# A change to a kernel

A Trainium2 kernel in raw Bass. Each change is traced through the code before it is run; then its result is given, and at the end why.

## The inputs

From the reference program:

~~~python
D_MODEL = 2048
BATCH = 1
SEQ = 256
DEPTH = 1
EPS = 1e-6
CHUNK = 128
A_GROUPS = 8
A_WIDTH = 1024
A_GROUP_DIM = A_WIDTH // A_GROUPS
B_WIDTH = 1024
SHORT_CONV = 3
ATTN_HEADS = 8
ATTN_HEAD_DIM = 128
C_WIDTH = ATTN_HEADS * ATTN_HEAD_DIM
IDX_HEADS = 16
IDX_HEAD_DIM = 64
TOPK_MAX = 256
Q_BLOCK = 128
NUM_BUCKETS = 32
MAX_DISTANCE = 128
NEG_INF = -1e30
SECTION_SIZES = (
    A_WIDTH, A_WIDTH, A_WIDTH,
    B_WIDTH, B_WIDTH, B_WIDTH, B_WIDTH,
    C_WIDTH, C_WIDTH, C_WIDTH, C_WIDTH,
    IDX_HEADS * IDX_HEAD_DIM, IDX_HEAD_DIM, IDX_HEADS,
    D_MODEL, D_MODEL, D_MODEL,
)
IN_COLS = 18512
kernel_name = "hybrid_gated_sgu_shortconv_dsa"
_drawn_inputs = setup_inputs
def setup_inputs(seed: int = 0) -> dict:
    key = jax.random.key(seed)
    ks = jax.random.split(key, 14)
    f32 = jnp.float32
    nrm = lambda k, shape, s: jax.random.normal(k, shape, f32) * s
    return {
        "x": nrm(ks[0], (BATCH, SEQ, D_MODEL), 1.0),
        "norm_g": 1.0 + nrm(ks[1], (DEPTH, D_MODEL), 0.02),
        "w_in": nrm(ks[2], (DEPTH, D_MODEL, IN_COLS), D_MODEL ** -0.5),
        "a_ws": nrm(ks[3], (DEPTH, A_GROUPS, CHUNK, CHUNK), CHUNK ** -0.5),
        "a_b": 1.0 + nrm(ks[4], (DEPTH, A_GROUPS, CHUNK), 0.1),
        "b_conv": nrm(ks[5], (DEPTH, SHORT_CONV, B_WIDTH), SHORT_CONV ** -0.5),
        "p_a": nrm(ks[6], (DEPTH, A_WIDTH, D_MODEL), A_WIDTH ** -0.5),
        "p_b": nrm(ks[7], (DEPTH, B_WIDTH, D_MODEL), B_WIDTH ** -0.5),
        "p_c": nrm(ks[8], (DEPTH, C_WIDTH, D_MODEL), C_WIDTH ** -0.5),
        "w_o": nrm(ks[9], (DEPTH, D_MODEL, D_MODEL), D_MODEL ** -0.5),
        "rel_bias": nrm(ks[10], (NUM_BUCKETS, ATTN_HEADS), 0.5),
        "final_g": 1.0 + nrm(ks[11], (D_MODEL,), 0.02),
    }
def setup_inputs(seed=0):
    import zlib
    import numpy as np
    out = dict(_drawn_inputs(seed))
    spreads = {}
    factors = {'norm_g': 3.01, 'final_g': 8.444, 'a_b': 5.079, 'rel_bias': 4.338}
    for name, (base, spread) in spreads.items():
        noise = np.random.default_rng([zlib.crc32(name.encode()), seed]).standard_normal(out[name].shape)
        drawn = base * np.exp(spread * noise) if base else spread * noise
        out[name] = __import__('jax').numpy.asarray(drawn.astype(out[name].dtype))
    for name, factor in factors.items():
        out[name] = (out[name] * factor).astype(out[name].dtype)
    return out
~~~

## The kernel

This version passes the check below. Parts that the changes do not touch are left out, as marked.

~~~python
from contextlib import ExitStack
import concourse.bass as bass
from concourse import mybir
F32 = mybir.dt.float32
F32R = mybir.dt.float32r
ACT = mybir.ActivationFunctionType
ALU = mybir.AluOpType
AX_X = mybir.AxisListType.X
P = 128
SEQ = 256
D = 2048
T = SEQ // P
KD = D // P
WIDTH = 1024
KW = WIDTH // P
HEADS = 8
IDX_HEADS = 16
IDX_DIM = 64
TOPK = 64
BUCKETS = 32
MAX_DISTANCE = 128
TAPS = 3
TURN = 32
QUARTERS = P // TURN
SKEW = 3 * P
EPS = 1e-6
NEG = -1e30
TAKEN = -3e38
# ... lines 29 to 35 stand in the diff
SUB = KD // KS
SUBP = KW // KS
A_U, A_V, A_Z = 0, 1024, 2048
B_G, B_C, B_X, B_Z = 3072, 4096, 5120, 6144
# ... lines 40 to 48 stand in the diff
PHASE4 = [(B_X, 4)]
PHASE5 = [(A_Z, 2), (A_U, 4), (G_B + 2 * N, 2)]
PHASE6 = [(G_C, 4), (G_A, 4)]
PHASE7 = [(G_B, 2)]
SUB1 = 0
SUB2 = SUB1 + 5 * SUB
SUB3 = SUB2 + 8 * SUB
SUB4 = SUB3 + 2 * SUB
SUB5 = SUB4 + 4 * SUB
SUB6 = SUB5 + 8 * SUB
# ... lines 59 to 78 stand in the diff
    with ExitStack() as ctx:
        def sb(name, shape, dt=F32):
            return ctx.enter_context(nc.sbuf_tensor(name, shape, dt))
        def sem(name):
            return ctx.enter_context(nc.semaphore(name))
# ... lines 84 to 91 stand in the diff
        yh = sb("yh", [P, 3 * KW, SEQ], F32R)
        yl = sb("yl", [P, 3 * KW, SEQ], F32R)
        keep = sb("keep", [P, T, KEEP * N])
        ws_t = sb("ws_t", [P, KW, P])
        ident = sb("ident", [P, P])
        flip_s = sb("flip_s", [P, P])
        iw = sb("iw", [P, T, IDX_HEADS])
        ab_t = sb("ab_t", [P, KW])
        conv_t = sb("conv_t", [P, TAPS, KW])
        stats = sb("stats", [P, 48])
        psum = ctx.enter_context(nc.psum_tensor("psum", [P, 8, N], F32))
        acc = [psum[:, t] for t in range(T)]
        bank = [psum[:, 2 + i] for i in range(6)]
# ... lines 105 to 107 left out
        def chunk(buf, slot, t):
            return buf[:, t, bass.ds(slot * N, N)]
        def block(buf, slot, i):
            return buf[:, :, bass.ds(slot * N + i * P, P)]
        def blk(ap):
            return ap.rearrange("p (a c) -> p a c", c=P)
        def blocks(ap):
            return ap.rearrange("p t (j b) -> p t j b", b=TURN)
        def turned(ap):
            return ap.rearrange("p (t j b) -> p t j b", j=QUARTERS, b=TURN)
        def mirrored(ap):
            return turned(ap)[:, :, :, ::-1]
        def merged_pair(j, i):
            first = (GA + j) * N + 2 * i * P
            return keep[:, :, first:first + 2 * P].rearrange("p t (k c) -> p k t c", c=P)
        def x_start(k):
            j, i = k // KS, k % KS
            first = (KD if j == 0 else 0) + (i * START // KS if j < FINE else i * SEQ)
            return start_s[j][:, first:first + SEQ]
        def w_start(k):
            j, i = k // KS, k % KS
            if j < FINE:
                first = (KD if j == 0 else 0) + i * START // KS + SEQ
                return start_s[j][:, first:first + N]
# ... lines 132 to 139 stand in the diff
            return first + k, keep[:, :, slot * N + k * P:slot * N + (k + 2) * P].rearrange("p t (k c) -> p k t c", c=P)
        x_s = section(keep, 4, 4)
        squared = keep[:, 0, 8 * N:16 * N]
        start_all = early.rearrange("p t c -> p (t c)")
        start_s = [keep[:, 1, 8 * N:8 * N + KD + START]] + [start_all[:, (j - 1) * START:j * START] for j in range(1, SUB)]
        g_t = start_s[0][:, 0:KD]
# ... lines 146 to 148 left out
        onehot = early[0:BUCKETS, 0, 2560:2560 + SKEW]
        rel = early[0:BUCKETS, 0, 3072:3072 + HEADS]
        table = early[0:HEADS, 0, 3584:3584 + SKEW]
        ik_n = keep[:, :, 7 * N:7 * N + IDX_DIM]
        iw_n = keep[:, :, 7 * N + IDX_DIM:7 * N + IDX_DIM + IDX_HEADS]
        bias = keep[:, 0, 8 * N:12 * N].rearrange("p (h s) -> p h s", h=HEADS)
# ... lines 155 to 166 stand in the diff
        qk_t = blk(qk_x)
        logit = keep[:, 1, 14 * N:14 * N + 384]
        prob = keep[:, 1, 15 * N:15 * N + 384]
# ... lines 170 to 172 left out
        nmax, rowsum, rrow = stats[:, 16:18], stats[:, 18:20], stats[:, 20:22]
# ... lines 174 to 176 left out
        conv_y = early[:, 0, 3 * N + SEQ:4 * N]
# ... lines 178 to 181 left out
        x_o = section(keep, 2, 4)
        fg_all = keep[:, 0, 10 * N:14 * N]
# ... lines 184 to 190 stand in the diff
        raw_loaded = [sem(f"raw_loaded{s}") for s in range(RING)]
        high_split = sem("high_split")
        low_split = sem("low_split")
        first_high, first_low, first_x = sem("first_high"), sem("first_low"), sem("first_x")
        sub_used = sem("sub_used")
        tile0_done = sem("tile0_done")
# ... lines 197 to 209 stand in the diff
        silu_ready, gate_step = sem("silu_ready"), sem("gate_step")
        qk_turned, qk_landed, logit_done = sem("qk_turned"), sem("qk_landed"), sem("logit_done")
        soft_step, prob_ready, prob_turned, prob_landed = sem("soft_step"), sem("prob_ready"), sem("prob_turned"), sem("prob_landed")
        pv_done, yc_step = sem("pv_done"), sem("yc_step")
# ... lines 214 to 220 stand in the diff
        wsg_ready, mix_done, ya_ready = sem("wsg_ready"), sem("mix_done"), sem("ya_ready")
        yh_ready, yl_ready = sem("yh_ready"), sem("yl_ready")
# ... lines 223 to 227 left out
        xf_ready, inv_ready, stored = sem("xf_ready"), sem("inv_ready"), sem("stored")
# ... lines 229 to 233 left out
        def _(sp):
# ... lines 235 to 237 left out
            def load(n, slot, k0, weights, col, width=N, fresh=False):
                if not fresh:
                    sp.wait_ge(low_split, n - RING + 1)
                sp.dma_start(raw[:, slot, 0:KS * width].rearrange("p (k c) -> p k c", k=KS),
                             weights[:, k0:k0 + KS, bass.ds(col, width)]).then_inc(raw_loaded[slot], 16)
            for g in range(FINE):
                for k in range(KS):
                    there = slice(0 if g == k == 0 else KD + (KS * g + k) * START // KS, KD + (KS * g + k + 1) * START // KS)
                    base = 0 if g == 0 else KD + g * START
                    sp.dma_start(start_s[g][:, there.start - base:there.stop - base], started[:, there]).then_inc(start_loaded[KS * g + k], 16)
# ... lines 248 to 260 stand in the diff
                    for g in range(SUB):
                        load(first + SUB * c + g, (SUB1 + g) % RING, KS * g, w_in_v, col + N * c)
                first += SUB * count
            with sp.Fori(0, 4) as j:
# ... lines 265 to 278 left out
            for i in range(2):
                half = slice(i * WIDTH, (i + 1) * WIDTH)
                sp.wait_ge(y_ready[i], 2)
                sp.dma_start(out_v[:, 0, half], y_out[:, 0, half]).then_inc(stored, 16)
# ... lines 283 to 288 left out
        def _(pool):
# ... lines 290 to 301 left out
            pool.wait_ge(small_loaded, 16 * 6)
            pool.affine_select(out=ws_t[:], in_=ws_t[:], compare_op=ALU.is_ge, fill=0.0, base=0,
                               pattern=[[0, KW], [1, P]], channel_multiplier=-1).then_inc(ws_masked, 1)
            pool.wait_ge(table_ready, 1)
            pool.dma_start(table_dram, table).then_inc(table_stored, 16)
            pool.wait_ge(table_stored, 16)
            for i in range(QUARTERS):
                pool.dma_start(bias[i * TURN:(i + 1) * TURN],
                               bass.AP(table_dram.tensor, P - TURN - i * TURN, [[1, TURN], [SKEW, HEADS], [1, SEQ]])).then_inc(bias_loaded, 16)
            def spill(src, away, spilled):
                count = src.shape[1] // P
                for i in range(QUARTERS):
                    pool.dma_start(bass.AP(away.tensor, i * TURN, [[P, TURN], [TURN * P, count * QUARTERS], [1, TURN]]),
                                   src[i * TURN:(i + 1) * TURN].rearrange("a (j b) -> a j b", b=TURN)).then_inc(spilled, 16)
            def fetch(dst, away, landed):
                count = dst.shape[1] // P
                pool.dma_start(blk(dst), bass.AP(away.tensor, 0, [[P, P], [P * P, count], [1, P]])).then_inc(landed, 16)
            def spill_branch(src, away, spilled, t):
                count = src.shape[2] // P
                for i in range(QUARTERS):
                    pool.dma_start(bass.AP(away.tensor, t * KW * P * P + i * TURN, [[P, TURN], [TURN * P, count * QUARTERS], [1, TURN]]),
                                   src[i * TURN:(i + 1) * TURN, t].rearrange("a (j b) -> a j b", b=TURN)).then_inc(spilled, 16)
            def fetch_branch(dst, away, landed):
# ... lines 325 to 337 stand in the diff
                for i in range(QUARTERS):
                    here = ap[i * TURN:(i + 1) * TURN]
                    if count + i >= 1:
                        pool.wait_ge(done, count + i)
                    pool.affine_select(out=here, in_=here, compare_op=ALU.is_ge, fill=NEG, base=(i + 1) * TURN - 1,
# ... lines 343 to 349 stand in the diff
            pool.wait_ge(bias_loaded, 16 * QUARTERS)
            for h in range(HEADS):
                pool.tensor_tensor(bias_m[:, h, 0:P], bias[:, h, P:SEQ], mask[:, 0:P], ALU.add).then_inc(bias_masked, 1)
                pool.tensor_tensor(bias_m[:, h, P:], bias[:, h], mask[:, P:], ALU.add).then_inc(bias_masked, 1)
            def fetch_probs(v):
                pool.wait_ge(prob_spilled, 64 * v + 64)
# ... lines 356 to 361 left out
            for v in range(HEADS):
# ... lines 363 to 366 left out
                pool.wait_ge(qk_spilled, 64 * v + 64)
# ... lines 368 to 413 left out
        def _(act):
# ... lines 415 to 423 left out
            act.wait_ge(const_ready, 1)
            act.activation(one_root, one, ACT.Sqrt)
            act.wait_ge(start_loaded[0], 16)
            def high_x(k):
                act.wait_ge(start_loaded[piece_of(k)], 16)
                act.activation(hh[:, k], x_start(k), ACT.Copy, scale=g_t[:, k:k + 1]).then_inc(hh_ready, 1)
            for k in range(FINE * KS):
                g, i = k // KS, k % KS
                half = slice(i * N, (i + 1) * N)
                act.wait_ge(start_loaded[k], 16)
                act.copy(wh[:, g, half], w_start(k)).then_inc(high_split if i else first_high, 1)
                if k + 1 < FINE * KS:
                    high_x(k + 1)
            for j in range(FINE, SUB):
                for k in range(KS * j, KS * j + KS):
                    high_x(k)
                if j >= RING:
                    act.wait_ge(sub_used, j + 1 - RING)
                act.copy(wh[:, j % RING], w_start(KS * j)).then_inc(high_split, 1)
            def square(i):
                t, half = i // 2, slice(i % 2 * WIDTH, (i % 2 + 1) * WIDTH)
                act.wait_ge(xn_loaded[i], 32)
                act.activation(squared[:, i * WIDTH:(i + 1) * WIDTH], x_s[:, t, half], ACT.Square, scale=D ** -0.5,
# ... lines 447 to 460 stand in the diff
                        square(g - 3)
# ... lines 462 to 474 stand in the diff
            def relus(i):
                act.wait_ge(index_done, i + 1)
# ... lines 477 to 508 stand in the diff
                        for t in range(T):
                            here = keep[:, t, CZ * N:(CZ + 2) * N]
                            z = act.activation(here, here, ACT.Silu, scale=inv[:, t:t + 1])
                        z.then_inc(silu_ready, 1)
                    if g == SUB - 1:
                        move(CH3 + c, chunk(keep, BC + c, 0))
# ... lines 515 to 520 left out
            act.wait_ge(evac[1], CH5)
            act.wait_ge(evac[0], CH5)
# ... lines 523 to 631 left out
        def _(dve):
# ... lines 633 to 650 left out
            for k in range(FINE * KS):
                g, i = k // KS, k % KS
                half = slice(i * N, (i + 1) * N)
                dve.wait_ge(*((high_split, g + 1) if i else (first_high, g + 1)))
                dve.tensor_tensor(wl[:, g, half], w_start(k), wh[:, g, half].bitcast(F32),
                                  ALU.subtract).then_inc(low_split if i else first_low, 1)
                low_x(k)
            for j in range(FINE, SUB):
# ... lines 659 to 661 left out
                dve.tensor_tensor(wl[:, j % RING], w_start(KS * j), wh[:, j % RING].bitcast(F32), ALU.subtract).then_inc(low_split, 1)
            def inverse():
                dve.wait_ge(root_done, 1)
                dve.reciprocal(inv, root).then_inc(norm_step, 1)
                dve.wait_ge(norm_step, 1)
                dve.wait_ge(var_done, 1)
                dve.tensor_tensor(tmp2, inv, var, ALU.mult).then_inc(norm_step, 1)
                dve.wait_ge(norm_step, 2)
                dve.tensor_tensor(tmp2, tmp2, inv, ALU.mult).then_inc(norm_step, 1)
                dve.wait_ge(norm_step, 3)
                dve.tensor_scalar(tmp2, tmp2, -0.5, 1.5, ALU.mult, ALU.add).then_inc(norm_step, 1)
                dve.wait_ge(norm_step, 4)
# ... lines 674 to 689 stand in the diff
                        dve.wait_ge(sq_done, 2 * T)
                        dve.scalar_tensor_tensor(var, ssq[:, :, 0], EPS, ssq[:, :, 1], ALU.add, ALU.add).then_inc(var_done, 1)
                    if c == 2 and g == 3:
# ... lines 693 to 700 stand in the diff
                for h in range(2):
                    dve.wait_ge(relu_ready, 2 * i + h + 1)
                    for t, s in enumerate((slice(0, P), slice(P, 384))):
                        if t == 0:
# ... lines 705 to 740 stand in the diff
                    t, s = n % 2, (slice(0, P), slice(P, 384))[n % 2]
                    if n == 0:
# ... lines 743 to 745 left out
                    dve.max(top8[:, t], score[:, s]).then_inc(top_step, 1)
                    dve.wait_ge(top_step, 2 * n + 1)
                    dve.match_replace(score[:, s], top8[:, t], score[:, s], TAKEN).then_inc(top_step, 1)
                    if g == SUB - 1:
# ... lines 750 to 756 stand in the diff
                        move(0, SUB4 + SUB * c + g, chunk(early, BX + c, 1))
                    split_ahead(SUB4, c, SUB, g)
            dve.wait_ge(evac[0], CH5)
            dve.wait_ge(evac[1], CH5)
            dve.tensor_tensor(section(early, BX), section(early, BX), section(keep, BC), ALU.mult).then_inc(gate_step, 1)
            dve.wait_ge(silu_ready, 2)
            dve.tensor_tensor(section(early, BG), section(early, BG), section(early, BZ), ALU.mult).then_inc(gate_step, 1)
            dve.wait_ge(bias_masked, 2 * QUARTERS + 2 * HEADS)
            def logits_masked(v):
                dve.wait_ge(logit_done, v + 1)
                dve.scalar_tensor_tensor(logit, bank[1][:, 0:384], SCALE,
                                         bias_m[:, bass.ds(v, 1)].rearrange("p a s -> p (a s)"),
                                         ALU.mult, ALU.add).then_inc(soft_step, 1)
# ... lines 770 to 773 left out
                dve.tensor_scalar(nmax, tmp2, -1.0, None, ALU.mult).then_inc(soft_step, 1)
            def turn_heads(v, i):
                if i >= 1:
                    dve.wait_ge(qk_landed, 16 * v)
                for w, slot in enumerate((Q, K)):
                    dve.transpose((turned if w else mirrored)(qk_b)[:, T * w:T * w + T], blocks(block(early, slot, v))).then_inc(qk_turned, 1)
# ... lines 780 to 947 left out
            def scale(t, i):
# ... lines 949 to 983 left out
        def _(pe):
            def product(n, slot, g, last, high, low, k0, q, ks=KS, free=None, dst=acc, tiles=range(T), close=False, width=N):
                pe.wait_ge(low_split, n + 1)
                w_h, w_l = (w[:, slot, 0:ks * width].rearrange("p (k c) -> p k c", k=ks) for w in (wh, wl))
                for t in tiles:
                    into = dst[t] if width == N else dst[t][:, 0:width]
                    tok = slice(t * P, (t + 1) * P)
                    if g == 0 and free is not None:
                        pe.wait_ge(free[t], q)
                    for j in range(ks):
                        h, l = high[:, k0 + j, tok], low[:, k0 + j, tok]
                        start, stop = g == 0 and j == 0, (last or close and t == 1) and j == ks - 1
                        pe.matmul(into, h, w_h[:, j], start=start, stop=False)
                        pe.matmul(into, h, w_l[:, j], start=False, stop=False)
                        mm = pe.matmul(into, l, w_h[:, j], start=False, stop=stop)
                    if last and t == 0:
                        mm.then_inc(tile0_done, 1)
                if T - 1 in tiles:
                    mm.then_inc(sub_used, 1)
            def transpose(dst, src, order=ident):
                return pe.transpose(dst, src, order[:])
# ... lines 1005 to 1007 left out
            def early_product(k0, count, slot, wait):
                w_h, w_l = (w[:, slot].rearrange("p (k c) -> p k c", k=KS)[:, k0 % KS:k0 % KS + count] for w in (wh, wl))
                high, low = wait
                tok = [slice(t * P, (t + 1) * P) for t in range(T)]
                pe.wait_ge(*high)
# ... lines 1013 to 1016 left out
                pe.wait_ge(*low)
# ... lines 1018 to 1021 left out
                for t in range(T):
                    for j in range(count):
                        mm = pe.matmul(acc[t], hl[:, k0 + j, tok[t]], w_h[:, j], start=False, stop=False)
                return mm
            for k in range(FINE * KS):
                g, i = k // KS, k % KS
                mm = early_product(k, 1, g, ((high_split, g + 1), (low_split, g + 1)) if i else ((first_high, g + 1), (first_low, g + 1)))
                if i:
                    mm.then_inc(sub_used, 1)
            for g in range(FINE, SUB):
                if g < SUB - 1:
# ... lines 1033 to 1058 stand in the diff
                        q, n = iq_s[:, h, t * P:(t + 1) * P], (t + 1) * P
# ... lines 1060 to 1079 stand in the diff
            with pe.Fori(0, 4) as c:
                for g in range(SUB):
                    product(SUB4 + SUB * c + g, (SUB1 + g) % RING, g, g == SUB - 1, hh, hl, KS * g, CH4 + c, free=evac)
            def values(v, i):
# ... lines 1084 to 1090 left out
                pe.matmul(bank[3][:, P:SEQ], p[2], vs[1], start=False, stop=True).then_inc(pv_done, 1)
            def logits(v, i):
# ... lines 1093 to 1097 left out
                pe.matmul(bank[1][:, P:384], q[1], qk_x[:, SEQ:], start=True, stop=True).then_inc(logit_done, 1)
# ... lines 1099 to 1131 left out
            def outputs(j, first):
                for n in range(3 * SUBP):
                    b, g = n // SUBP, n % SUBP
                    free = evac if b == 0 or not first else None
# ... lines 1136 to 1155 left out
            for i in range(2):
                cols, dst = slice(i * SEQ, (i + 1) * SEQ), psum[:, i, 0:SEQ]
                for k in range(RING * KS, KD):
                    slot, j = (SUB1 + k // KS) % RING, k % KS
                    w_h, w_l = (w[:, slot].rearrange("p (k c) -> p k c", k=KS)[:, j, cols] for w in (wh, wl))
                    pe.matmul(dst, hh[:, k, P:], w_h, start=k == RING * KS, stop=False)
                    pe.matmul(dst, hh[:, k, P:], w_l, start=False, stop=False)
                    mm = pe.matmul(dst, hl[:, k, P:], w_h, start=False, stop=k == KD - 1)
                    if i == 1 and k % KS == KS - 1:
                        mm.then_inc(sub_used, 1)
                if i == 0:
                    mm.then_inc(half_done, 1)
# ... lines 1168 to 1174 stand in the diff
def first_visit(c):
    return c if isinstance(c, int) else 3
_INS = ['x', 'norm_g', 'w_in', 'a_ws', 'a_b', 'b_conv', 'p_a', 'p_b', 'p_c', 'w_o', 'rel_bias', 'final_g']
def _constants():
    import numpy as np
    eye = np.eye(P, dtype=np.float32)
# ... lines 1181 to 1184 left out
    onehot = (np.arange(BUCKETS)[:, None] == bucket[None]).astype(np.float32)
    flip = eye.reshape(QUARTERS, TURN, P)[:, ::-1].reshape(P, P)
    return {"flip": np.ascontiguousarray(flip), "buckets": onehot}
def kernel(**inputs):
# ... lines 1189 to 1192 left out
    arrays = {name: np.ascontiguousarray(inputs[name]) for name in _INS}
# ... lines 1194 to 1196 left out
    arrays["b_conv"] = np.ascontiguousarray(arrays["b_conv"][0].reshape(TAPS * KW, P).T)
    arrays.update(_constants())
    x_turned = arrays["x"][0].T.reshape(KD, P, SEQ).transpose(1, 0, 2)
    w_first = arrays["w_in"][0][:, C_Z:C_Z + N].reshape(KD, P, N).transpose(1, 0, 2)
    pieces = [arrays["norm_g"]]
    for j in range(SUB):
# ... lines 1203 to 1208 stand in the diff
    r = run_bass_kernel_spmd(nc, [arrays], core_ids=[0])
    return r.results[0]["out"]
~~~

## The check

Each version is built for the chip and then run in the instruction-level simulator with its race detector on. The run must end, and the outputs must be finite and agree with the reference within bounds. A version can fail by a data race, a semaphore race, a deadlock, NaN or inf, wrong values, a read of memory that it has not written, or a refusal by the build. The simulator fills memory that was never written with NaN and refuses most reads of bytes that still belong to an earlier tile. The race detector takes semaphore waits and drains, with what follows from them, as order. Queue order serves between TensorE's matmuls and transposes, except in the row-tile case below; on another engine it does not order a compute instruction's write after an earlier compute instruction's read, whatever the distance. It also counts as data races, when nothing orders them, two engines on one PSUM bank and 32-partition quadrant, reads included; two matmuls from different row tiles of one tiling mode into one bank and quadrant; and two Pool instructions in which different Q7 cores both read or both write the same 16 partitions, the cores being counted from each operand's start partition. A wait on an engine's compute instruction covers its earlier compute instructions. Most reads of SBUF or PSUM bytes last written under another tensor's name are refused, padding included.

## Change 1, to the kernel above

~~~diff
--- before.py
+++ after.py
@@ -29,7 +29,7 @@
 SCALE = float(P) ** -0.5
 WARM_UP = 8
 START = 2 * (SEQ + 512)
-FINE = 2
+FINE = 3
 N = 512
 RING = 4
 KS = 2
@@ -40,9 +40,10 @@
 C_Q, C_K, C_V, C_Z = 7168, 8192, 9216, 10240
 I_Q, I_K = 11264, 12288
 G_A, G_B, G_C = 12368, 14416, 16464
-IQW = 368
-IQ_CHUNKS = 3
-IQ_LAST = 288
+MID = 296
+LATE = 64
+IQW = SEQ - LATE
+IQB = N // P
 PHASE1 = [(C_Z, 2)]
 PHASE2 = [(C_Q, 6), (B_G, 2)]
 PHASE3 = [(B_C, 2)]
@@ -59,20 +60,20 @@
 SUB7 = SUB6 + 8 * SUB
 SUBP0 = SUB7 + 2 * SUB
 SUBO = SUBP0 + 4 * 3 * SUBP
-CH1, CH2, CH3, CH4, CH5, CH6, CH7, CHP, CHO = 0, 5, 13, 15, 19, 27, 35, 37, 49
+CH1, CH2, CH3, CH4, CH5, CH6, CH7, CHP, CHO = 0, 3, 11, 13, 17, 25, 33, 35, 47
 Q, K, V, BG, BX, BZ = 0, 2, 4, 6, 8, 10
 EARLY = 12
 CZ, IQ, BC, AZ, YB, AU, AV, GB, GC, GA = 0, 2, 2, 2, 2, 4, 6, 6, 10, 14
 KEEP = 18
 def trunk(nc, x, norm_g, w_in, a_ws, a_b, b_conv, p_a, p_b, p_c, w_o, rel_bias, final_g,
-          flip, buckets, started, out):
+          flip, buckets, started, middle, out):
     table_dram = nc.dram_tensor("bias_table", (HEADS, SKEW), F32).ap()
-    iq_away, prob_away, qk_away, cg_away = (nc.dram_tensor(f"{n}_away", (w, P, P), F32).ap()
-                                            for n, w in (("iq", T), ("prob", 3), ("qk", 2 * T), ("cg", 2 * T)))
+    prob_away, qk_away, cg_away = (nc.dram_tensor(f"{n}_away", (w, P, P), F32).ap()
+                                   for n, w in (("prob", 3), ("qk", 2 * T), ("cg", 2 * T)))
     merged_away = nc.dram_tensor("merged_away", (2 * KW, P, P), F32).ap()
     yc_away, ya_away = (nc.dram_tensor(f"{n}_away", (T, KW, P, P), F32).ap() for n in ("yc", "ya"))
     rows = lambda w: w.rearrange("(k p) n -> p k n", p=P)
-    w_in_v, w_o_v = rows(w_in[0]), rows(w_o[0])
+    w_in_v, w_o_v, middle_v = rows(w_in[0]), rows(w_o[0]), rows(middle)
     p_v = [rows(p_c[0]), rows(p_a[0]), rows(p_b[0])]
     x_v = x[0].rearrange("(t p) d -> p t d", p=P)
     out_v = out[0].rearrange("(t p) d -> p t d", p=P)
@@ -84,8 +85,8 @@
         raw = sb("raw", [P, RING, KS * N])
         wh = sb("wh", [P, RING, KS * N], F32R)
         wl = sb("wl", [P, RING, KS * N], F32R)
-        hh = sb("hh", [P, KD, SEQ], F32R)
-        hl = sb("hl", [P, KD, SEQ], F32R)
+        hx = sb("hx", [P, 2, KD, SEQ], F32R)
+        hh, hl = hx[:, 0], hx[:, 1]
         guard = nc.sbuf_tensor("early", [P, T, EARLY * N], F32)
         early = guard.__enter__()
         guard.__exit__(None, None, None)
@@ -132,8 +133,14 @@
             return start_s[j][:, KS * SEQ:]
         def high_of(k):
             return (hh_ready, k) if k else (first_x, 1)
-        def queries(c, t):
-            return keep[:, t, IQ * N + c * IQW:IQ * N + c * IQW + (IQW if c < IQ_CHUNKS - 1 else IQ_LAST)]
+        def queries(c):
+            return keep[:, 1, bass.ds(IQ * N + c * IQW, IQW)]
+        def low_queries(b):
+            return keep[:, 0, IQ * N + b * IQW:IQ * N + (b + 1) * IQW]
+        def reversed_quarters(ap):
+            return ap.rearrange("p (a b) -> p a b", b=TURN)[:, :, ::-1]
+        def rest_of_c(t):
+            return keep[:, t, CZ * N + N + MID:CZ * N + 2 * N], ik_n[:, t], iw_n[:, t]
         def branch_pair(i):
             slot, first = ((CZ, 0), (AU, KW), (YB, 2 * KW))[i // 4]
             k = 2 * (i % 4)
@@ -155,12 +162,13 @@
         bias_m = keep[:, 0, 12 * N:18 * N].rearrange("p (h s) -> p h s", h=HEADS)
         score = keep[:, 0, 4 * N:4 * N + 384]
         relu = keep[:, 0, 5 * N:5 * N + 768].rearrange("p (h s) -> p h s", h=2)
-        iq_b = keep[:, 1, 4 * N:4 * N + SEQ]
-        iq_x = keep[:, 1, 5 * N:5 * N + SEQ]
         ik_h, ik_l = yl[:, 4 * N // SEQ * 2], yl[:, 4 * N // SEQ * 2 + 1]
         iq_s = yl[:, 4 * N // SEQ * 2 + 2:4 * N // SEQ * 2 + 4]
         halves = (slice(0, IDX_DIM), slice(IDX_DIM, P))
+        turned_keys, turned_weights = bank[5][0:IDX_DIM, 0:SEQ], bank[3][:, SKEW:SKEW + T * IDX_HEADS]
         mask = keep[:, 1, 6 * N:6 * N + 384]
+        def iq_bank(c, b):
+            return bank[((0, 1, 2, 4), (3, 5, 0, 1))[c][b]]
         top8 = stats[:, 0:16].rearrange("p (b c) -> p b c", b=2)
         qk_b = keep[:, 1, 12 * N:13 * N]
         qk_x = keep[:, 1, 13 * N:14 * N]
@@ -184,7 +192,7 @@
         y_out = section(keep, 14, 4)
         ssq = stats[:, 22:32].rearrange("p (t c) -> p t c", t=T)
         var, root, inv, tmp2 = stats[:, 32:34], stats[:, 34:36], stats[:, 36:38], stats[:, 38:40]
-        rest, warm = stats[:, 40:42], stats[:, 42:43]
+        rest, warm, inv_sq = stats[:, 40:42], stats[:, 42:43], stats[:, 44:46]
         start_loaded = [sem(f"start_loaded{i}") for i in range(SUB + FINE)]
         xn_loaded = [sem(f"xn_loaded{i}") for i in range(2 * T)]
         ident_ready, small_loaded = sem("ident_ready"), sem("small_loaded")
@@ -197,13 +205,14 @@
         evac = [sem(f"evac{t}") for t in range(T)]
         sq_done, var_done, root_done = sem("sq_done"), sem("var_done"), sem("root_done")
         norm_step = sem("norm_step")
-        const_ready, ik_done, ik_ready = sem("const_ready"), sem("ik_done"), sem("ik_ready")
+        const_ready, keys_turned, ik_ready = sem("const_ready"), sem("keys_turned"), sem("ik_ready")
+        inv_sq_ready, zero_ready = sem("inv_sq_ready"), sem("zero_ready")
         blank_ready = sem("blank_ready")
         hh_ready, hl_ready, iw_ready = sem("hh_ready"), sem("hl_ready"), sem("iw_ready")
         ws_masked = sem("ws_masked")
         table_done, table_ready, table_stored = sem("table_done"), sem("table_ready"), sem("table_stored")
-        bias_loaded, iwf_done = sem("bias_loaded"), sem("iwf_done")
-        iq_turned, iq_landed = sem("iq_turned"), sem("iq_landed")
+        bias_loaded = sem("bias_loaded")
+        iq_done, iq_copied, iq_summed = sem("iq_done"), sem("iq_copied"), sem("iq_summed")
         iq_high, iq_low = sem("iq_high"), sem("iq_low")
         index_done, relu_ready, score_step = sem("index_done"), sem("relu_ready"), sem("score_step")
         score_masked, top_step, mask_ready, bias_masked = sem("score_masked"), sem("top_step"), sem("mask_ready"), sem("bias_masked")
@@ -214,7 +223,7 @@
         rrow_ready, norm_prob = sem("rrow_ready"), sem("norm_prob")
         cg_turned, cg_landed = sem("cg_turned"), sem("cg_landed")
         conv_step = sem("conv_step")
-        iq_spilled, qk_spilled, prob_spilled = sem("iq_spilled"), sem("qk_spilled"), sem("prob_spilled")
+        qk_spilled, prob_spilled = sem("qk_spilled"), sem("prob_spilled")
         cg_spilled, yc_spilled, ya_spilled = sem("cg_spilled"), sem("yc_spilled"), sem("ya_spilled")
         yc_turned, yc_landed = sem("yc_turned"), sem("yc_landed")
         ya_turned, ya_landed = sem("ya_turned"), sem("ya_landed")
@@ -248,13 +257,15 @@
             for g in range(FINE, SUB):
                 sp.dma_start(start_s[g], started[:, KD + g * START:KD + (g + 1) * START]).then_inc(start_loaded[FINE + g], 16)
             for g in range(SUB):
-                load(SUB + g, g % RING, KS * g, w_in_v, C_Z + N, fresh=g < RING)
+                load(SUB + g, g % RING, KS * g, middle_v, 0, MID, fresh=g < RING)
                 if g >= RING:
                     load_rows(2 * (g - RING))
                     load_rows(2 * (g - RING) + 1)
-            for c in range(IQ_CHUNKS):
-                for g in range(SUB):
-                    load(SUB * (2 + c) + g, g % RING, KS * g, w_in_v, I_Q + IQW * c, IQW)
+            for g in range(SUB):
+                load(2 * SUB + g, g % RING, KS * g, middle_v, MID, MID)
+            for c in range(2):
+                for g in range(SUB):
+                    load(SUB * (3 + c) + g, g % RING, KS * g, w_in_v, I_Q + N * c)
             first = SUB2
             for col, count in PHASE2 + PHASE3 + PHASE4 + PHASE5 + PHASE6 + PHASE7:
                 with sp.Fori(0, count) as c:
@@ -325,13 +336,6 @@
                 count = dst.shape[2] // P
                 for t in range(T):
                     pool.dma_start(blk(dst[:, t]), bass.AP(away.tensor, t * KW * P * P, [[P, P], [P * P, count], [1, P]])).then_inc(landed, 16)
-            for c in range(KW):
-                pool.wait_ge(iq_turned, c + 1)
-                spill(iq_b, iq_away, iq_spilled)
-                pool.wait_ge(iq_spilled, 64 * c + 64)
-                if c >= 1:
-                    pool.wait_ge(iq_low, c)
-                fetch(iq_x, iq_away, iq_landed)
             pool.wait_ge(score_step, 1 + 4 * HEADS)
             pool.wait_ge(ws_masked, 1)
             def causal(ap, done, count):
@@ -343,7 +347,7 @@
                                        pattern=[[-1, P]], channel_multiplier=-1).then_inc(done, 1)
             for n, c in enumerate((0, SEQ)):
                 causal(score[:, c:c + P], score_masked, QUARTERS * n)
-            pool.wait_ge(mask_ready, 1)
+            pool.wait_ge(mask_ready, 3)
             for c in (0, SEQ):
                 causal(mask[:, c:c + P], bias_masked, QUARTERS * (c // SEQ))
             pool.wait_ge(bias_masked, 2 * QUARTERS)
@@ -447,14 +451,24 @@
                                accum_out=ssq[:, t, i % 2:i % 2 + 1]).then_inc(sq_done, 1)
             def move_out(c):
                 act.wait_ge(tile0_done, c + 1)
-                if c < 2:
-                    act.copy(chunk(keep, CZ + c, 0), acc[0]).then_inc(evac[0], 1)
-                elif c < 4:
-                    act.activation(queries(c - 2, 0), acc[0][:, 0:IQW], ACT.Copy, scale=inv[:, 0:1]).then_inc(evac[0], 1)
+                if c == 0:
+                    act.copy(chunk(keep, CZ, 0), acc[0]).then_inc(evac[0], 1)
+                elif c == 1:
+                    act.copy(keep[:, 0, CZ * N + N:CZ * N + N + MID], acc[0][:, 0:MID]).then_inc(evac[0], 1)
                 else:
-                    act.activation(queries(c - 2, 0), acc[0][:, 0:IQ_LAST], ACT.Copy, scale=inv[:, 0:1])
-                    act.activation(keep[:, 0, 7 * N:7 * N + IQW - IQ_LAST], acc[0][:, IQ_LAST:IQW], ACT.Copy,
-                                   scale=inv[:, 0:1]).then_inc(evac[0], 1)
+                    act.wait_ge(inv_sq_ready, 1)
+                    z, k, w = rest_of_c(0)
+                    act.copy(z, acc[0][:, 0:N - MID])
+                    act.activation(k, acc[0][:, N - MID:N - MID + IDX_DIM], ACT.Copy, scale=inv[:, 0:1])
+                    act.activation(w, acc[0][:, N - MID + IDX_DIM:MID], ACT.Copy, scale=inv_sq[:, 0:1]).then_inc(evac[0], 1)
+            def copy_low(c, b):
+                if b < IQB - 1:
+                    act.wait_ge(iq_done, (IQB - 1) * c + b + 1)
+                else:
+                    act.wait_ge(sub_used, SUB * (3 + c) + SUB)
+                if c:
+                    act.wait_ge(iq_summed, b + 1)
+                act.copy(low_queries(b), iq_bank(c, b)[:, IQW:2 * IQW]).then_inc(iq_copied, 1)
             for c in range(5):
                 for g in range(0 if c else RING, SUB):
                     if c == 1 and 3 <= g < 7:
@@ -462,13 +476,16 @@
                     if c == 2 and g == 1:
                         act.wait_ge(var_done, 1)
                         act.activation(root, var, ACT.Sqrt).then_inc(root_done, 1)
-                    if c == 2 and g == SUB - 1:
-                        act.wait_ge(inv_ready, 1)
                     if c == 3 and g == 4:
                         act.wait_ge(table_done, 1)
                         act.copy(table, bank[3][0:HEADS, 0:SKEW]).then_inc(table_ready, 1)
-                    if g == SUB - 1:
+                        act.mul(iw[:], turned_weights.rearrange("p (t h) -> p t h", t=T),
+                                IDX_HEADS ** -0.5 * IDX_DIM ** -0.5).then_inc(iw_ready, 1)
+                    if g == SUB - 1 and c < 3:
                         move_out(c)
+                    if g == SUB - 1 and c >= 3:
+                        for b in range(IQB):
+                            copy_low(c - 3, b)
                     n = SUB * c + g + RING
                     act.wait_ge(sub_used, n - RING + 1)
                     split(n, n % RING, n // RING, KS * width_of(n))
@@ -477,32 +494,27 @@
                 act.wait_ge(score_step, 4 * i + 1)
                 for h in range(2):
                     act.activation(relu[:, h], bank[1 + h][:, 0:384], ACT.Relu).then_inc(relu_ready, 1)
-            def high_queries(c, first):
-                act.wait_ge(iq_landed, 16 * c + 16)
-                if not first:
+            def high_queries(c):
+                if first_visit(c) >= 1:
                     act.wait_ge(index_done, c)
-                act.copy(iq_s[halves[0], 0], iq_x[halves[0]])
-                act.copy(iq_s[halves[1], 1], iq_x[halves[1]]).then_inc(iq_high, 1)
-            def index_chunk(c, before, after):
-                for g in range(SUB):
-                    if g == 2 and before:
-                        relus(c - 1)
+                for h, half in enumerate(halves):
+                    high = act.copy(iq_s[half, h, LATE:], queries(c)[half])
+                high.then_inc(iq_high, 1)
+            def index_chunk(c):
+                for g in range(SUB):
+                    if g == 1:
+                        high_queries(c)
                     if g == 5:
-                        high_queries(c, not before)
-                    if g == 4 and not before:
-                        act.wait_ge(iwf_done, 1)
-                        act.mul(iw[:], bank[5][:, 0:T * IDX_HEADS].rearrange("p (t h) -> p t h", t=T),
-                                IDX_HEADS ** -0.5 * IDX_DIM ** -0.5).then_inc(iw_ready, 1)
-                    if g == 6 and after:
                         relus(c)
                     if g == SUB - 1:
                         move(CH2 + c, chunk(early, c, 0))
                     split_ahead(SUB2, c, SUB, g)
-            index_chunk(0, False, False)
+            act.wait_ge(iq_summed, 2 * IQB)
+            act.wait_ge(zero_ready, 1)
+            index_chunk(0)
             act.wait_ge(table_stored, 16)
-            with act.Fori(1, 7) as c:
-                index_chunk(c, True, False)
-            index_chunk(7, True, True)
+            with act.Fori(1, KW) as c:
+                index_chunk(c)
             for c in range(2):
                 for g in range(SUB):
                     if c == 0 and g == 1:
@@ -674,16 +686,30 @@
                 dve.tensor_tensor(inv, inv, tmp2, ALU.mult).then_inc(inv_ready, 1)
                 steps[0] = 4
                 dve.wait_ge(inv_ready, 1)
+                dve.tensor_tensor(inv_sq, inv, inv, ALU.mult).then_inc(inv_sq_ready, 1)
             def move_out(c):
                 dve.wait_ge(sub_used, SUB * c + SUB)
-                if c < 2:
-                    dve.tensor_copy(chunk(keep, CZ + c, 1), acc[1]).then_inc(evac[1], 1)
-                elif c < 4:
-                    dve.tensor_scalar(queries(c - 2, 1), acc[1][:, 0:IQW], inv[:, 1:2], None, ALU.mult).then_inc(evac[1], 1)
+                if c == 0:
+                    dve.tensor_copy(chunk(keep, CZ, 1), acc[1]).then_inc(evac[1], 1)
+                elif c == 1:
+                    dve.tensor_copy(keep[:, 1, CZ * N + N:CZ * N + N + MID], acc[1][:, 0:MID]).then_inc(evac[1], 1)
                 else:
-                    dve.tensor_scalar(queries(c - 2, 1), acc[1][:, 0:IQ_LAST], inv[:, 1:2], None, ALU.mult)
-                    dve.tensor_scalar(keep[:, 1, 7 * N:7 * N + IQW - IQ_LAST], acc[1][:, IQ_LAST:IQW], inv[:, 1:2], None,
-                                      ALU.mult).then_inc(evac[1], 1)
+                    dve.wait_ge(inv_sq_ready, 1)
+                    z, k, w = rest_of_c(1)
+                    dve.tensor_copy(z, acc[1][:, 0:N - MID])
+                    dve.tensor_scalar(k, acc[1][:, N - MID:N - MID + IDX_DIM], inv[:, 1:2], None, ALU.mult)
+                    dve.tensor_scalar(w, acc[1][:, N - MID + IDX_DIM:MID], inv_sq[:, 1:2], None, ALU.mult).then_inc(evac[1], 1)
+            def turned_halves():
+                dve.wait_ge(keys_turned, 1)
+                for half in halves:
+                    dve.tensor_copy(ik_h[half], turned_keys).then_inc(ik_ready, 1)
+                dve.wait_ge(ik_ready, 2)
+                for half in halves:
+                    dve.tensor_tensor(ik_l[half], turned_keys, ik_h[halves[0]].bitcast(F32), ALU.subtract).then_inc(ik_ready, 1)
+            def sum_queries(c, b):
+                dve.wait_ge(iq_copied, IQB * c + b + 1)
+                dve.tensor_tensor(reversed_quarters(queries(IQB * c + b)), iq_bank(c, b)[:, 0:IQW].rearrange("p (a b) -> p a b", b=TURN),
+                                  low_queries(b).rearrange("p (a b) -> p a b", b=TURN), ALU.add).then_inc(iq_summed, 1)
             for c in range(5):
                 for g in range(0 if c else RING, SUB):
                     if c == 2 and g == 0:
@@ -693,8 +719,15 @@
                         inverse()
                     if c == 3 and g == 0:
                         dve.memset(score, 0.0).then_inc(score_step, 1)
-                    if g == SUB - 1:
+                        dve.memset(iq_s[:, :, 0:LATE].bitcast(F32), 0.0).then_inc(zero_ready, 1)
+                        dve.memset(mask[0:LATE, 0:P], 0.0).then_inc(mask_ready, 1)
+                    if c == 3 and g == 4:
+                        turned_halves()
+                    if g == SUB - 1 and c < 3:
                         move_out(c)
+                    if g == SUB - 1 and c >= 3:
+                        for b in range(IQB):
+                            sum_queries(c - 3, b)
                     n = SUB * c + g + RING
                     split(n, n % RING, KS * width_of(n))
             def scores(i):
@@ -705,36 +738,23 @@
                             dve.wait_ge(score_step, 4 * i + 2 * h + 1)
                         dve.scalar_tensor_tensor(score[:, s], relu[:, h, s], iw[:, t, bass.ds(2 * i + h, 1)],
                                                  score[:, s], ALU.mult, ALU.add).then_inc(score_step, 1)
-            dve.wait_ge(evac[0], CH2)
-            def index_chunk(c, before, after):
-                for g in range(SUB):
-                    if g == 0:
-                        if before:
-                            dve.wait_ge(iq_landed, 16 * c)
-                        dve.transpose(mirrored(iq_b), blocks(block(keep, IQ, c))).then_inc(iq_turned, 1)
-                    if g == 4 and before:
-                        scores(c - 1)
-                    if g == 4 and not before:
-                        keys = bank[4][0:IDX_DIM, 0:SEQ]
-                        dve.wait_ge(ik_done, 1)
-                        for half in halves:
-                            dve.tensor_copy(ik_h[half], keys).then_inc(ik_ready, 1)
-                        dve.wait_ge(ik_ready, 2)
-                        for half in halves:
-                            dve.tensor_tensor(ik_l[half], keys, ik_h[halves[0]].bitcast(F32), ALU.subtract).then_inc(ik_ready, 1)
-                    if g == 5:
-                        dve.wait_ge(iq_high, c + 1)
-                        for h in range(2):
-                            low = dve.tensor_tensor(iq_s[halves[1 - h], h], iq_x[halves[h]], iq_s[halves[h], h].bitcast(F32),
-                                                    ALU.subtract)
-                        low.then_inc(iq_low, 1)
+            def low_parts(c):
+                dve.wait_ge(iq_high, c + 1)
+                for h, half in enumerate(halves):
+                    low = dve.tensor_tensor(iq_s[halves[1 - h], h, LATE:], queries(c)[half], iq_s[half, h, LATE:].bitcast(F32),
+                                            ALU.subtract)
+                low.then_inc(iq_low, 1)
+            def index_chunk(c):
+                for g in range(SUB):
+                    if g == 2:
+                        low_parts(c)
+                    if g == 6:
+                        scores(c)
                     if g == SUB - 1:
                         move(0, SUB2 + SUB * c + g, chunk(early, c, 1))
                     split_ahead(SUB2, c, SUB, g)
-                    if g == SUB - 1 and after:
-                        scores(c)
             for c in range(KW):
-                index_chunk(c, c >= 1, c == KW - 1)
+                index_chunk(c)
             for c in range(2):
                 for g in range(SUB):
                     n = SUB * c + g
@@ -750,7 +770,8 @@
                         move(0, SUB3 + n, chunk(keep, BC + c, 1))
                     split_ahead(SUB3, c, SUB, g)
             dve.wait_ge(top_step, 2 * 2 * TOPK // 8)
-            dve.tensor_scalar(mask, score, 0.5 * TAKEN, NEG, ALU.is_gt, ALU.mult).then_inc(mask_ready, 1)
+            for there in (mask[LATE:, 0:P], score[LATE:, 0:P]), (mask[:, P:], score[:, P:]):
+                dve.tensor_scalar(*there, 0.5 * TAKEN, NEG, ALU.is_gt, ALU.mult).then_inc(mask_ready, 1)
             with dve.Fori(0, 4) as c:
                 for g in range(SUB):
                     if g == SUB - 1:
@@ -1033,26 +1054,57 @@
                     early_product(KS * g, KS, g % RING, ((high_split, g + 1), (low_split, g + 1))).then_inc(sub_used, 1)
                 else:
                     product(g, g % RING, g, True, hh, hl, KS * g, 0)
-            for c in range(1, 5):
-                for g in range(SUB):
-                    product(SUB * c + g, g % RING, g, g == SUB - 1, hh, hl, KS * g, CH1 + c, free=evac,
-                            width=width_of(SUB * c + g))
-                    if c == 3 and g == 2:
-                        pe.wait_ge(small_loaded, 16 * 6)
-                        pe.matmul(bank[3][0:HEADS, 0:SKEW], rel, onehot, start=True, stop=True).then_inc(table_done, 1)
+            for c in range(1, 3):
+                for g in range(SUB):
+                    product(SUB * c + g, g % RING, g, g == SUB - 1, hh, hl, KS * g, CH1 + c, free=evac, width=MID)
+            def bias_rows():
+                pe.wait_ge(small_loaded, 16 * 6)
+                pe.matmul(turned_weights, flip_s[:], iw_n, start=True, stop=True)
+                pe.matmul(bank[3][0:HEADS, 0:SKEW], rel, onehot, start=True, stop=True).then_inc(table_done, 1)
             def turn_keys():
                 pe.wait_ge(ident_ready, 2)
                 for t in range(T):
                     pe.wait_ge(evac[t], CH2)
                 for t in range(T):
-                    mm = transpose(bank[4][0:IDX_DIM, t * P:(t + 1) * P], ik_n[:, t])
-                mm.then_inc(ik_done, 1)
-                pe.matmul(bank[5][:, 0:T * IDX_HEADS], flip_s[:], iw_n, start=True, stop=True).then_inc(iwf_done, 1)
-            def index(i, first=False):
+                    mm = transpose(turned_keys[:, t * P:(t + 1) * P], ik_n[:, t])
+                mm.then_inc(keys_turned, 1)
+            def free_bank(c, b):
+                if c and b == 0:
+                    pe.wait_ge(table_ready, 1)
+                    pe.wait_ge(iw_ready, 1)
+                elif c and b == 1:
+                    pe.wait_ge(ik_ready, 4)
+                elif c:
+                    pe.wait_ge(iq_summed, b - 1)
+            def queries_product(c, g):
+                n = SUB * (3 + c) + g
+                pe.wait_ge(low_split, n + 1)
+                w_h, w_l = (w[:, g % RING].rearrange("p (k c) -> p k c", k=KS) for w in (wh, wl))
+                for b in range(IQB):
+                    if g == 0:
+                        free_bank(c, b)
+                    both = iq_bank(c, b)[:, 0:2 * IQW].rearrange("p (a q) -> p a q", a=2)
+                    cols = slice(b * P, (b + 1) * P)
+                    for j in range(KS):
+                        k = KS * g + j
+                        if k < KD - 1:
+                            pe.matmul(both, w_h[:, j, cols], hx[:, :, k, LATE:], start=k == 0, stop=False)
+                            mm = pe.matmul(both[:, 0], w_l[:, j, cols], hh[:, k, LATE:], start=False, stop=False)
+                        else:
+                            pe.matmul(both[:, 0], w_l[:, j, cols], hh[:, k, LATE:], start=False, stop=False)
+                            mm = pe.matmul(both, w_h[:, j, cols], hx[:, :, k, LATE:], start=False, stop=True)
+                    if g == SUB - 1 and b < IQB - 1:
+                        mm.then_inc(iq_done, 1)
+                mm.then_inc(sub_used, 1)
+            for c in range(2):
+                for g in range(SUB):
+                    queries_product(c, g)
+                    if c == 0 and g == 2:
+                        turn_keys()
+                        bias_rows()
+            def index(i):
                 pe.wait_ge(iq_low, i + 1)
-                if first:
-                    pe.wait_ge(ik_ready, 4)
-                else:
+                if first_visit(i) >= 1:
                     pe.wait_ge(relu_ready, 2 * i)
                 for h in range(2):
                     for t, s in enumerate((slice(0, P), slice(P, 384))):
@@ -1060,20 +1112,14 @@
                         pe.matmul(bank[1 + h][:, s], q, ik_h[:, 0:n], start=True, stop=False)
                         mm = pe.matmul(bank[1 + h][:, s], q, ik_l[:, 0:n], start=False, stop=True)
                 mm.then_inc(index_done, 1)
-            def index_chunk(c, before, after, first=False):
+            def index_chunk(c):
                 for g in range(SUB):
                     product(SUB2 + SUB * c + g, (SUB1 + g) % RING, g, g == SUB - 1, hh, hl, KS * g, CH2 + c, free=evac)
-                    if g == 2 and not before:
-                        turn_keys()
-                    if g == 1 and before:
-                        index(c - 1, first)
-                    if g == 5 and after:
+                    if g == 4:
                         index(c)
-            index_chunk(0, False, False)
-            index_chunk(1, True, False, first=True)
-            with pe.Fori(2, 7) as c:
-                index_chunk(c, True, False)
-            index_chunk(7, True, True)
+            index_chunk(0)
+            with pe.Fori(1, KW) as c:
+                index_chunk(c)
             for c in range(2):
                 for g in range(SUB):
                     product(SUB3 + SUB * c + g, (SUB1 + g) % RING, g, g == SUB - 1, hh, hl, KS * g, CH3 + c, free=evac)
@@ -1168,7 +1214,7 @@
 def piece_of(k):
     return k if k < FINE * KS else k // KS + FINE
 def width_of(n):
-    return IQW if 2 * SUB <= n < SUB2 else N
+    return MID if SUB <= n < 3 * SUB else N
 def paired(n):
     early = SUB - 2
     return (n // early, n % early) if n < 2 * early else ((n - 2 * early) // 2, early + n % 2)
@@ -1203,6 +1249,7 @@
         x, w = ([a[:, KS * j + i] for i in range(KS)] for a in (x_turned, w_first))
         pieces += [piece for pair in zip(x, w) for piece in pair] if j < FINE else x + w
     arrays["started"] = np.concatenate(pieces, axis=1)
+    arrays["middle"] = np.concatenate([arrays["w_in"][0][:, C_Z + N:C_Z + 2 * N], arrays["w_in"][0][:, I_K:G_A]], axis=1)
     args = [nc.dram_tensor(name, a.shape, F32, kind="ExternalInput").ap() for name, a in arrays.items()]
     out = nc.dram_tensor("out", (1, SEQ, D), F32, kind="ExternalOutput").ap()
     trunk(nc, *args, out)
~~~

### Trace

1. Hunks in order.
 - FINE 2→3: start pieces, `start_loaded`.
 - MID, LATE, IQW=192, IQB=4 replace the query widths.
 - CH2 and later drop by 2.
 - `middle` input is added and `iq_away` is dropped.
 - `hx` holds `hh` and `hl`.
 - New `queries`, `low_queries`, `rest_of_c`, `iq_bank`; `turned_keys` in bank[5], `turned_weights` in bank[3].
 - `inv_sq` at stats 44:46; new semaphores.
 - SP loads reordered.
 - Pool query spills removed; `mask_ready` wait becomes 3.
 - ACT: new `move_out`, `copy_low`, `high_queries`, `index_chunk`.
 - DVE: `inv_sq`, `turned_halves`, `sum_queries`, `low_parts`, memsets, split mask write.
 - PE: `queries_product`, `bias_rows`, `turn_keys`, `index` at g==4.
 - `width_of`, host `middle`.

2. FINE. The fine sp loads fill start_loaded[0..5], the coarse ones `FINE + g` = 6..10, and the size is SUB+FINE=11. `piece_of(6)` = 6//2+3 = 6 and `piece_of(15)` = 10. For g=2, `there` begins at KD+4·768 and base is KD+2·1536, offset 0. ACT's k=4,5 raise first_high to 3 and high_split to 3; PE waits those numbers, and sub_used reaches 3 before g=3. Slot 2 is below RING. The waits before the rel/onehot loads are left out; rel already lies in start_s[3], beyond the newly fine piece.

3. Widths. `middle` has 512+80=592=2·296 columns. Loads n=8..15 and 16..23 use MID and n=24..39 use N. `width_of` gives MID for 8≤n<24, matching. Second chunk: 216 columns of C_Z, then 64 keys, then 16 weights: 216+64+16=296. `rest_of_c` begins at CZ·N+N+296 and is 216 wide, meeting the first part exactly.

4. Do the chunk counts agree? tile0_done is raised by c=0,1,2 only, and evac likewise, so both reach 3=CH2. `index_chunk(0)` waits evac≥3. Later bases all fall by 2, the number of chunks that no longer use acc. sub_used still rises once per n, through `queries_product`'s final `mm`. It closes.

5. Normalisation. `inv_sq` is written after `inv_ready` is waited; ACT and DVE wait inv_sq_ready before reading. ACT's root at c=2, g=1 precedes DVE's `inverse()` at g=3, which precedes both move_outs at g=7, so there is no cycle. Queries stay unscaled, but inv is positive and passes through Relu, so weight·inv² with keys·inv gives the same product. Stats 44:46 overlaps none of the printed stats aliases.

6. Query matmul. Stationary is w_h [128,128]; moving is hx[:, :, k, 64:], [128,2,192], 384 columns within a 2 KiB bank. k=0 starts both halves. w_l adds only into half 0. k=15 puts w_l first and then closes both. Result: half 0 = wh·hh + wl·hh, half 1 = wh·hl; their sum equals the former three-term product, transposed. Each open group has its own bank, so no start clears another's bits.

7. Banks. c=0 uses 0,1,2,4 and c=1 uses 3,5,0,1. After g=2, `turn_keys` writes bank[5] and `bias_rows` bank[3]. The table matmul's start follows the weights matmul in bank[3]: does it destroy columns 384:416? The Trainium skill's PSUM page says the start clears bits, not data, and the weights group is complete. Reuse: bank[3] waits table_ready and iw_ready; bank[5] waits ik_ready 4, after both subtractions; bank[0] waits iq_summed 1, bank[1] iq_summed 2. All readers are covered.

8. ACT and DVE on one bank. `copy_low(c,b)` waits iq_done 3c+b+1, or sub_used 32/40 for b=3. DVE's `sum_queries` waits iq_copied 4c+b+1 before touching the bank. So reads by the two are ordered. For c=1, ACT overwrites low_queries(b) after iq_summed b+1. `tensor_tensor` has one PSUM input and one SBUF input, legal.

9. SBUF. low_queries spans 1024..1792 at t=0, below score at 2048. queries spans 1024..2560 at t=1, below mask at 3072. Slot 4 at t=1 held x_s. Could the sum overwrite unread x? DVE waits `sq_done` 2·T at c=2, so squares are finished. The same wait covers score and mask memsets. ACT's `ik_n` write over x_s follows inv_sq_ready, which follows that wait. DVE writes chunk(keep,BC,1) over queries only after its own iq_high waits, and ACT writes slots 2 and 3 at t=0 after iq_summed 8.

10. Deadlock? ACT at c=3, g=4 waits table_done; splits through n=31 are issued, while PE needs 26. DVE's `turned_halves` needs keys_turned from the same place. At g=7 the query chunk needs splits to 31, present. PE's c=1, g=0 needs iq_summed 2, which depends only on c=0 results. No cycle.

11. First index trip: ACT waits iq_summed 8 and zero_ready; high at g=1, low at g=2 (iq_high 1), PE index after g=4 (iq_low 1), relus at g=5, scores at g=6. Middle, c=3: ACT waits index_done 3, PE waits iq_low 4 and relu_ready 6. Last, c=7: index_done 7, iq_low 8, relu_ready 14; relus end at 16 and scores bring score_step to 33, the Pool wait. PE's overwrite of banks 1 and 2 on the first trip follows the eighth sum through iq_high and iq_low. DVE's overwrite of low halves follows index_done through iq_high.

12. Removed waits. DVE no longer waits evac[0], but its transpose of ACT-written queries is gone too. `iw` is ACT-written and DVE reads it after relu_ready, a later ACT instruction. ACT's later Silu over DVE's CZ half follows iq_summed. iw_n and ik_n are read by PE after evac 3 and ident_ready 2.

13. Are the skipped tokens right? Tokens 0..63 have at most 64 causal keys and TOPK=64, so all are chosen. iq_s columns 0:64 are zeroed before PE reads; score rows stay finite. Mask rows 0..63 get 0 by memset, the other regions by two writes; mask_ready totals 3 and the causal fill follows. The quarter reversal never crosses 64, and 192 is six quarters, so `reversed_quarters` matches `flip_s`. Head order 2c+h agrees with halves of each 128 columns.

14. Operand shapes. DVE's cross-half writes have both inputs in one quadrant. The memset goes into an F32R tensor through a bitcast; zero has the same bits in both. Whether the builder objects to that producer is not visible. hx occupies the same bytes as hh plus hl.

15. No fault is met. The riskiest access is the reuse of banks 3, 5, 0 and 1 in the second query chunk; `pe.wait_ge(iq_summed, b - 1)` and the table, iw and ik waits close it. Residual doubt lies in the omitted start-up loads. The forecast is a pass.

Verdict before the run: it passes the check (chance of passing: 82 in 100).

### Result

The version passed the check. It also gave the right result on a Trainium2 chip.

## Why change 1 passed

A near version failed with a data race:

~~~text
PsumBankConflict: PSUM bank conflict (core 0): DVE READ(psum) and the earlier Activation READ(psum) both use PSUM bank 7, partitions 0-31, and nothing orders them: the earlier instruction is Activation instruction #63 and engine DVE is only synchronized with Activation instructions through #61.
Prior Instruction I-1603 : ACT Activation wait:S[keys_turned]>=1 out=[dt.float32@iw_set:[[32, 128], [1, 32]]] in=[dt.float32@psum_set+3840:[[4096, 128], [1, 32]], 0, 0.03125, 0] func=ActivationFunctionType.Identity  update:S[iw_ready]++1
[cut]
~~~

From that version to this one:

~~~diff
--- before.py
+++ after.py
@@ -166,5 +166,5 @@
         iq_s = yl[:, 4 * N // SEQ * 2 + 2:4 * N // SEQ * 2 + 4]
         halves = (slice(0, IDX_DIM), slice(IDX_DIM, P))
-        turned_keys, turned_weights = bank[5][0:IDX_DIM, 0:SEQ], bank[5][:, SEQ:SEQ + T * IDX_HEADS]
+        turned_keys, turned_weights = bank[5][0:IDX_DIM, 0:SEQ], bank[3][:, SKEW:SKEW + T * IDX_HEADS]
         mask = keep[:, 1, 6 * N:6 * N + 384]
         def iq_bank(c, b):
@@ -480,5 +480,4 @@
                         act.wait_ge(table_done, 1)
                         act.copy(table, bank[3][0:HEADS, 0:SKEW]).then_inc(table_ready, 1)
-                        act.wait_ge(keys_turned, 1)
                         act.mul(iw[:], turned_weights.rearrange("p (t h) -> p t h", t=T),
                                 IDX_HEADS ** -0.5 * IDX_DIM ** -0.5).then_inc(iw_ready, 1)
@@ -1061,4 +1060,5 @@
             def bias_rows():
                 pe.wait_ge(small_loaded, 16 * 6)
+                pe.matmul(turned_weights, flip_s[:], iw_n, start=True, stop=True)
                 pe.matmul(bank[3][0:HEADS, 0:SKEW], rel, onehot, start=True, stop=True).then_inc(table_done, 1)
             def turn_keys():
@@ -1067,12 +1067,12 @@
                     pe.wait_ge(evac[t], CH2)
                 for t in range(T):
-                    transpose(turned_keys[:, t * P:(t + 1) * P], ik_n[:, t])
-                pe.matmul(turned_weights, flip_s[:], iw_n, start=True, stop=True).then_inc(keys_turned, 1)
+                    mm = transpose(turned_keys[:, t * P:(t + 1) * P], ik_n[:, t])
+                mm.then_inc(keys_turned, 1)
             def free_bank(c, b):
                 if c and b == 0:
                     pe.wait_ge(table_ready, 1)
+                    pe.wait_ge(iw_ready, 1)
                 elif c and b == 1:
                     pe.wait_ge(ik_ready, 4)
-                    pe.wait_ge(iw_ready, 1)
                 elif c:
                     pe.wait_ge(iq_summed, b - 1)
@@ -1101,6 +1101,6 @@
                     queries_product(c, g)
                     if c == 0 and g == 2:
+                        turn_keys()
                         bias_rows()
-                        turn_keys()
             def index(i):
                 pe.wait_ge(iq_low, i + 1)
~~~

The easiest place to break is the key and weight set-up, where ACT and DVE read PSUM together. In the near version `turned_keys` and `turned_weights` shared `bank[5]`, which is PSUM bank 7. The message's offset 3840 is 7·512+256, the `SEQ` column of that bank, and its update is `iw_ready`, so the earlier read is `act.mul(iw[:], ...)`. The DVE side is likely a read in `turned_halves()`. Both waited only `keys_turned`, which orders each after PE but not against the other.

The passing line puts `turned_weights` at `bank[3][:, SKEW:SKEW + T * IDX_HEADS]`. ACT alone reads the table and the weights there, and DVE alone reads the keys in `bank[5]`. DVE next reads `bank[3]` in `sum_queries(1, 0)`, after `iq_copied` 5, a later ACT instruction. The weights matmul precedes the one raising `table_done`, so that wait covers both. `free_bank` holds PE's reuse of `bank[3]` for `table_ready` and `iw_ready`, and of `bank[5]` for `ik_ready` 4.

The deciding rule is that two engines may not use one PSUM bank and 32-partition quadrant when nothing orders them, reads included. The message states it, and the Trainium skill's PSUM page reports the same collision measured on trn2. The near version on a chip: not run.

The trace in hindsight. The forecast was right. Step 7 did most of the work: it placed keys in bank[5] and weights in bank[3] and recounted every reuse wait, and step 8 ordered the query-bank reads. Neither asked whether ACT's weight read and DVE's key read, running side by side, share a bank; that is the risk the near version shows, so the closing is partial. Step 15 named PE's reuse, a neighbouring risk.
Step 2 placed `rel` but not `onehot`, whose columns 2560 to 2944 lie inside the newly fine `start_s[2]`; its load waits are left out. Step 2 rested on left-out lines, and step 14 left the builder open. The pass settles the bitcast memset for the builder, and shows no fault from the start-up loads or stats aliases.

To carry over. When a change packs small PSUM results that ACT and DVE each evacuate, check for every bank and quadrant which engines read it and whether a wait orders those reads against each other, since a shared wait on PE orders neither reader.
